# A change to a kernel

A Trainium2 kernel in raw Bass. Each change is traced through the code before it is run; then its result is given, and at the end why.

## The inputs

From the reference program:

~~~python
D_MODEL = 1024
BATCH = 1
SEQ = 512
DEPTH = 2
GRID_W = 64
CTX_LEN = 256
N_MIXERS = 2
N_SSD_LAYERS = (DEPTH + N_MIXERS - 1) // N_MIXERS
N_ATTN_LAYERS = DEPTH // N_MIXERS
EPS = 1e-6
SSD_EXPAND = 2
D_INNER = SSD_EXPAND * D_MODEL
SSD_HEADDIM = 64
SSD_HEADS = D_INNER // SSD_HEADDIM
SSD_GROUPS = 8
SSD_HPG = SSD_HEADS // SSD_GROUPS
D_STATE = 128
CONV_W = 5
SSD_CHUNK = 128
CONV_DIM = D_INNER + 2 * SSD_GROUPS * D_STATE
SSD_IN_DIM = 2 * D_INNER + 2 * SSD_GROUPS * D_STATE + 2 * SSD_HEADS
HEAD_DIM = 64
N_Q_HEADS = D_MODEL // HEAD_DIM
N_KV_HEADS = 4
Q_PER_KV = N_Q_HEADS // N_KV_HEADS
D_ATTN = N_Q_HEADS * HEAD_DIM
QKV_DIM = (N_Q_HEADS + 2 * N_KV_HEADS) * HEAD_DIM
ROPE_AXIS_DIM = HEAD_DIM // 2
ROPE_THETA = 10000.0
Q_BLOCK = 128
N_EXPERTS = 16
D_EXPERT = D_MODEL
EC_CAPACITY = 2
DEPTH_2 = 1
CHUNK = 64
N_MEM = 256
BRANCH_WIDTH = 512
N_BRANCH = 3
LRU_WIDTH = BRANCH_WIDTH
LRU_BLOCKS = 8
LRU_BLOCK = LRU_WIDTH // LRU_BLOCKS
CONV_WIDTH = 4
LRU_C = 8.0
def setup_inputs(seed=0):
    out = dict(first_inputs(seed))
    for name, value in second_inputs(seed + 1).items():
        if name != "x":
            out[name + "_2"] = value
    return out
def setup_inputs(seed=0):
    import zlib
    import numpy as np
    out = dict(_drawn_inputs(seed))
    spreads = {}
    factors = {'attn_q_norm_w': 8.0,
     'attn_k_norm_w': 8.0,
     'lru_b_a_2': 22.642,
     'lru_b_x_2': 8.0,
     'pool_scale_2': 4.909,
     'b_gate_2': 8.0,
     'g_mix_post_2': 3.454,
     'g_mem_pre_2': 4.44,
     'g_mem_kv_2': 2.959,
     'g_mem_post_2': 13.894,
     'g_ffn_pre_2': 11.422,
     'g_ffn_post_2': 22.021}
    for name, (base, spread) in spreads.items():
        noise = np.random.default_rng([zlib.crc32(name.encode()), seed]).standard_normal(out[name].shape)
        drawn = base * np.exp(spread * noise) if base else spread * noise
        out[name] = __import__('jax').numpy.asarray(drawn.astype(out[name].dtype))
    for name, factor in factors.items():
        out[name] = (out[name] * factor).astype(out[name].dtype)
    return out
~~~

## The kernel

This version passes the check below. Parts that the changes do not touch are left out, as marked.

~~~python
import itertools
from contextlib import ExitStack
import numpy as np
import concourse.bass as bass
from concourse import mybir
F32 = mybir.dt.float32
F32R = mybir.dt.float32r
BF16 = mybir.dt.bfloat16
ALU = mybir.AluOpType
ACT = mybir.ActivationFunctionType
AX = mybir.AxisListType
P = 128
D = 1024
KD = D // P
LAT, CTX = 512, 256
NL, NC = LAT // P, CTX // P
# ... lines 17 to 20 left out
DI = 2048
H = 32
HD = 64
G = 8
HPG = H // G
# ... lines 26 to 30 left out
E = 16
# ... lines 32 to 38 left out
SLOT = 4096
AREA = 34848
# ... lines 41 to 44 left out
PICK = (2 * LAT // E, 2 * CTX // E)
PICKS = sum(PICK)
# ... lines 47 to 61 left out
        self.ahead = self.done_ahead = 0
# ... lines 63 to 66 left out
        first, before = len(self.ends), self.marks
# ... lines 68 to 72 left out
        before, blocks_before, out = self.marks, self.blocks_p, []
        self.done_ahead, self.ahead = self.ahead, 0
# ... lines 75 to 114 left out
        self.ahead = len(blocks)
# ... lines 116 to 128 left out
    def load_to(self, sp, end):
        while self.loaded < min(end, self.limit):
            k = self.loaded
            if k >= SLOTS:
                for sem, count in self.ends[k - SLOTS]:
                    sp.wait_ge(sem, count)
            src = self.plan[k]
            sp.dma_start(self.view(k, src.shape[1], src.shape[2]), src).then_inc(self.landed[k % SLOTS], 16)
            self.loaded += 1
# ... lines 138 to 141 left out
        self.ins, self.layer, self.slots, self.landed = env.ins, layer, slots, landed
# ... lines 143 to 145 left out
    def load_to(self, sp, end):
        for n in range(self.loaded, min(end, CHUNKS * E)):
            e, c = divmod(n, CHUNKS)
            name, part = (("moe_w1", "moe_w3")[c % 2], c // 2) if c < 4 else ("moe_w2", c - 4)
            src = self.ins[name][self.layer, e][part * HALF:(part + 1) * HALF, :].rearrange("(k p) n -> p k n", p=P)
            if n >= len(self.slots):
                sp.wait_ge(*self.released(n - len(self.slots)))
            sp.dma_start(self.view(n), src).then_inc(self.landed[n % len(self.slots)], 16)
            self.loaded = n + 1
    def wait(self, eng, n):
        eng.wait_ge(self.landed[n % len(self.slots)], 16 * (n // len(self.slots) + 1))
class Stage:
    def __init__(self, env, base):
        self.env = env
# ... lines 160 to 162 left out
        self.bank = self.env.sem_banks[self.env.stage % 2]
# ... lines 164 to 172 left out
    def sbr(self, name, shape, dtype=F32R):
# ... lines 174 to 176 left out
    def sem(self, name):
        num = self.bank[self.n]
        self.n += 1
        return self.es.enter_context(self.env.nc.semaphore(f"{name}_{self.env.stage}", num))
# ... lines 181 to 189 left out
def carve(env, at, shape):
    size = int(np.prod(shape[1:]))
    assert at + size <= AREA
    v = env.area[0:shape[0], at:at + size]
    if len(shape) == 3:
        v = v.rearrange("p (a b) -> p a b", a=shape[1])
    elif len(shape) == 4:
        v = v.rearrange("p (a b c) -> p a b c", a=shape[1], b=shape[2])
    return v
def carve_r(env, name, at, shape, dtype=F32R):
# ... lines 200 to 221 left out
        loaded, masks, turned = st.sem("rows_loaded"), st.sem("masks_made"), st.sem("rows_turned")
# ... lines 223 to 235 left out
        ps = env.ps
# ... lines 237 to 289 left out
def col(env, name, i=0):
# ... lines 291 to 293 left out
    def __init__(self, env, st, chunks, banks, keep=()):
        self.env, self.chunks, self.banks, self.keep = env, chunks, banks, keep
# ... lines 296 to 300 left out
        self.summed, self.added, self.turned = st.sem("partials_summed"), st.sem("bias_added"), st.sem("mod_turned")
        self.filed, self.stored = st.sem("columns_filed"), st.sem("mod_stored")
# ... lines 303 to 310 left out
        for i, (layer, c) in enumerate(self.chunks):
# ... lines 312 to 323 left out
        env, bank = self.env, self.banks[0]
# ... lines 325 to 358 left out
        env, (layer, c) = self.env, self.chunks[i]
# ... lines 360 to 371 left out
        for i, (layer, c) in enumerate(self.chunks):
# ... lines 373 to 377 left out
class ModulateFours:
    def __init__(self, env, st, chunks, banks, keep=()):
        self.env, self.chunks, self.banks, self.keep = env, chunks, banks, keep
# ... lines 381 to 386 left out
        self.summed, self.added, self.turned = st.sem("fours_summed"), st.sem("bias_added"), st.sem("fours_turned")
        self.filed, self.stored, self.cleared = st.sem("columns_filed"), st.sem("mod_stored"), st.sem("rows_cleared")
# ... lines 389 to 397 left out
        for i, (layer, c) in enumerate(self.chunks):
# ... lines 399 to 411 left out
        env, bank = self.env, self.banks[0]
# ... lines 413 to 448 left out
    def file(self, dve, b):
        env = self.env
        dve.wait_ge(self.turned, b + 1)
        turned = env.ps[:, self.banks[1], :].rearrange("p (k r) -> p r k", r=P)
        for i in range(4):
            layer, c = self.chunks[4 * b + i]
# ... lines 455 to 465 left out
        for i, (layer, c) in enumerate(self.chunks):
# ... lines 467 to 469 left out
    def kept(self, sp):
        sp.wait_ge(self.stored, 16 * sum(c // 2 in self.keep for _, c in self.chunks))
def prologue(env, base, hT):
    ps, ring = env.ps, env.ring_
# ... lines 474 to 482 left out
        scaled, turned, out, high, low = (st.sem("rows_scaled"), st.sem("turned"), st.sem("features_out"), st.sem("high_parts"),
                                          st.sem("low_parts"))
# ... lines 485 to 570 left out
        mm = pe.matmul(out, a, b, start=start and n == 0, stop=stop and n == 2)
    return mm
def norm_turn(env, base, src, hT, groups, width=D, token_out=None, load=None, keep=None, ssd=False, ahead=(), first=None, tiled=False):
    parts = isinstance(hT, tuple)
    ps, ring = env.ps, env.ring_
    nt = sum(g[1] for g in groups)
    kd = width // P
    with Stage(env, base) as st:
# ... lines 579 to 588 left out
        scaled, turned = st.sem("rows_scaled"), st.sem("turned")
# ... lines 590 to 592 left out
        kept = st.sem("copy_kept")
# ... lines 594 to 769 left out
def ssd_project(env, t, base):
    ps, ring, ins = env.ps, env.ring_, env.ins
    nz, nx = DI // HALF, (DI + 2 * G * NS) // HALF
    ft = nx * 4
    with Stage(env, base) as st:
# ... lines 775 to 787 left out
        conv, silu, turned, filed = st.sem("convolved"), st.sem("activated"), st.sem("turned"), st.sem("filed")
# ... lines 789 to 804 left out
        g0 = 2 + NT * nz
# ... lines 806 to 838 left out
        def _(pe):
# ... lines 840 to 883 left out
            for f in range(ft):
# ... lines 885 to 887 left out
                for o, w_ in two_w:
                    if g >= g0 + 4:
                        pe.wait_ge(out, g - 3)
                    elif g == g0:
                        pe.wait_ge(out, g0)
# ... lines 893 to 914 left out
        def _(act):
# ... lines 916 to 933 left out
            for f in range(ft):
                if f >= 2:
                    act.wait_ge(conv, f - 1)
                for j, (o, m, at) in enumerate(((0, LAT, PADL), (LAT, CTX, LATP + PADL))):
                    g = g0 + 2 * f + j
                    act.wait_ge(ring.done, m0 + closed[g])
                    act.activation(pad[:, f % 2, at:at + m], ps[:, (g - g0) % 4, 0:m], ACT.Copy).then_inc(out, 1)
# ... lines 941 to 952 left out
        def _(dve):
# ... lines 954 to 979 left out
            for f in range(ft):
# ... lines 981 to 985 left out
                dve.wait_ge(out, g0 + 2 * f + 2)
# ... lines 987 to 991 left out
                for j in range(1, TAPS):
                    dve.drain()
                    last = dve.scalar_tensor_tensor(c, pad[:, f % 2, j:j + width], col(env, "ssd_conv_w", j * 32 + f), c,
                                                    ALU.mult, ALU.add)
                last.then_inc(conv, 1)
# ... lines 997 to 999 left out
def ssd_scan(env, t, base):
    ps = env.ps
    W = HPG * HD
# ... lines 1003 to 1020 left out
    with Stage(env, base) as st:
# ... lines 1022 to 1035 left out
        picks, blocks_ = st.sb("group_rows", [P, 2 * G]), st.sb("block_of_row", [P, HPG])
# ... lines 1037 to 1140 left out
        def _(act):
# ... lines 1142 to 1154 left out
            def exponentials(u):
# ... lines 1156 to 1160 left out
                for d in range(2):
                    act.wait_ge(bc_s, 2 * u + d + 1)
                    for h in range(HPG):
                        hh = d * H + g * HPG + h
                        last = act.activation(ex[:, u % 3, d, h * P:(h + 1) * P], spread_at(u, d)[:, h * P:(h + 1) * P], ACT.Exp,
                                              bias=nacum[:, c, hh:hh + 1])
                    last.then_inc(exp_s, 1)
            exponentials(0)
            exponentials(1)
            for n, (m, d, i, c, g) in enumerate(units):
                if n in nth:
                    exponentials(nth[n] + 2)
                elif n in slim_nth:
# ... lines 1174 to 1177 left out
                    for h in range(HPG):
                        w, hh = slice(h * HD, (h + 1) * HD), g * HPG + h
                        dst = t.y[:, c, hh * HD:(hh + 1) * HD] if d == 0 else ys[:, k % 2, w]
                        last = act.activation(dst, ps[:, 4 + n % 2, w], ACT.Copy, scale=ea[:, c, d * H + hh:d * H + hh + 1])
                    last.then_inc(slim_s, 1)
        @block.gpsimd
        def _(pool):
            pool.wait_ge(sums_v, 1)
            hv = lambda x: x.rearrange("p (h e) -> p h e", e=HD)
            def scale_x(m, g0, g1):
# ... lines 1188 to 1193 left out
                last = pool.tensor_tensor(hv(xde[:, m % 2, w]), hv(xs[:, m % 2, w]), sp_(de), ALU.mult)
                last.then_inc(xd_s, 1)
# ... lines 1196 to 1201 left out
            for n, (m, d, i, c, g) in enumerate(units):
                yv = t.y[:, c, g * W:(g + 1) * W]
                if skips(n):
# ... lines 1205 to 1208 left out
                    last = pool.tensor_tensor(hv(yv if fresh else dx), hv(xs[:, m % 2, g * W:(g + 1) * W]),
                                              dsk[:, g * HPG:(g + 1) * HPG].unsqueeze(2).broadcast_to([P, HPG, HD]), ALU.mult)
                    if not fresh:
# ... lines 1212 to 1214 left out
                        if d == 0 or c != steps[0][2]:
                            last = pool.tensor_tensor(yv, yv, dx, ALU.add)
                    last.then_inc(skip_s, 1)
# ... lines 1218 to 1286 left out
def project_add(env, base, X, hT, kd, gate=None, norm=None, load=None, out=None, ahead=None):
    ps, ring = env.ps, env.ring_
    nk = -(-kd // KD)
    with Stage(env, base) as st:
# ... lines 1291 to 1295 left out
        rooted, summed, stored = st.sem("rooted"), st.sem("rows_summed"), st.sem("rows_stored")
# ... lines 1297 to 1308 left out
        def _(sp):
# ... lines 1310 to 1315 left out
            if out is not None:
                for j in range(NL):
                    sp.wait_ge(summed, j + 1)
                    sp.dma_start(out[j * P:(j + 1) * P, :], X[:, j, :]).then_inc(stored, 16)
                sp.wait_ge(stored, 16 * NL)
# ... lines 1321 to 1391 left out
def project_add_turn(env, base, X, hT, kd, norm, parts, gain, ahead, keep=None, memory=None):
    ps, ring = env.ps, env.ring_
    with Stage(env, base) as st:
# ... lines 1395 to 1399 left out
        weighed, summed, kept = st.sem("first_halves_weighed"), st.sem("rows_summed"), st.sem("copy_kept")
        row_squared, row_eps, row_rooted = st.sem("rows_squared"), st.sem("rows_eps_in"), st.sem("rows_rooted")
        scaled, turned, high, parted = st.sem("rows_scaled"), st.sem("turned"), st.sem("high_parts"), st.sem("parts_made")
# ... lines 1403 to 1414 left out
        bank = (lambda k: (4, 5, 6, 7, 0, 1, 4, 5)[k]) if memory is not None else (lambda k: k)
# ... lines 1416 to 1421 left out
        def _(sp):
            sp.dma_start(spread, norm.partition_broadcast(P)).then_inc(row_in, 16)
            ring.load_to(sp, len(ring.ends) + SLOTS)
            if keep is not None:
                sp.wait_ge(summed, NL)
                sp.dma_start(keep.rearrange("t p d -> p t d"), X[:, 0:NL, :]).then_inc(kept, 16)
                sp.wait_ge(kept, 16)
# ... lines 1429 to 1486 left out
        def _(act):
# ... lines 1488 to 1495 left out
            def row_square(j):
                act.wait_ge(summed, j + 1)
                act.drain()
                act.activation(row_junk, X[:, j, :], ACT.Square, scale=float(D) ** -0.5, accum_out=ms[:, j:j + 1]).then_inc(row_squared, 1)
# ... lines 1500 to 1599 left out
def gate_out(env, base, y, rstd, parts, X, gates, load):
    ps, ring = env.ps, env.ring_
# ... lines 1602 to 1604 left out
    with Stage(env, base) as st:
# ... lines 1606 to 1609 left out
        eps_in, turned, high, low = st.sem("eps_in"), st.sem("banks_turned"), st.sem("high_parts"), st.sem("low_parts")
# ... lines 1611 to 1619 left out
        bank = lambda b: ps[:, 6 + b % 2, :]
# ... lines 1621 to 1704 left out
        def _(dve):
# ... lines 1706 to 1742 left out
            dve.wait_ge(rows_in, 16 * len(gates))
            dve.wait_ge(x_in, 16 * len(load))
            leave(0)
# ... lines 1746 to 1752 stand in the diff
    rows = 48 if nt == NL else 80
    rounds = PICK[0] // 8
    with Stage(env, nt * D) as st:
# ... lines 1756 to 1773 left out
        assert st.at <= top
        w_in, squared, eps_in, rooted = st.sem("router_in"), st.sem("squared"), st.sem("eps_in"), st.sem("rooted")
        inverse, stored, kept = st.sem("rstd_ready"), st.sem("rows_stored"), st.sem("sum_kept")
        scaled = st.sem("rows_scaled")
        turned, out_a, out_v = st.sem("turned"), st.sem("even_halves_out"), st.sem("odd_halves_out")
        router, shifted, logit = st.sem("router_ready"), st.sem("shift_summed"), st.sem("logits_done")
# ... lines 1780 to 1785 stand in the diff
        def _(sp):
            sp.dma_start(rw, env.ins["moe_router_w"][layer].rearrange("(k p) e -> p k e", p=P)).then_inc(w_in, 16)
            if nt > NL:
                sp.dma_start(env.sum_dram[layer][0:nt * P, :].rearrange("(t p) d -> p t d", p=P), X[:, 0:nt, :]).then_inc(kept, 16)
            start(sp)
            sp.wait_ge(stored, 16 * nt)
            if nt > NL:
                sp.wait_ge(kept, 16)
        @block.gpsimd
# ... lines 1795 to 1800 stand in the diff
                for h in range(2):
                    b = 2 * (i % 3) + h
                    if i >= 3:
# ... lines 1804 to 1850 left out
        def _(act):
            for i in range(nt):
# ... lines 1853 to 1856 left out
                act.activation(junk, X[:, i, :], ACT.Square, scale=float(D) ** -0.5, accum_out=ss[:, i:i + 1]).then_inc(squared, 1)
# ... lines 1858 to 1863 left out
            for i in range(nt):
                act.activation(rows_out[:, i, :], X[:, i, :], ACT.Copy, scale=rstd[:, i:i + 1]).then_inc(scaled, 1)
                act.wait_ge(scaled, i + 1)
                act.dma_start(env.xn_dram[layer][i * P:(i + 1) * P, :], rows_out[:, i, :]).then_inc(stored, 16)
        @block.vector
        def _(dve):
# ... lines 1870 to 1917 left out
            for u, (o, m) in enumerate(lists):
                last = dve.tensor_tensor(aff[:, :, 32 * u:32 * u + E], lg[:, o:o + m, :],
# ... lines 1920 to 1950 left out
            dve.scalar_tensor_tensor(change, first[0], float(-2 * P), second[0], ALU.add, ALU.subtract)
            dve.drain()
            dve.tensor_tensor(change, change, won, ALU.mult)
            dve.drain()
# ... lines 1955 to 1963 stand in the diff
            if nt > NL:
                for n in range(2):
                    dve.tensor_scalar(env.spots_c[n * r:(n + 1) * r, :], ps[n * r:(n + 1) * r, 1, 128 + 64:128 + 64 + E], 2.0,
                                      float(2 * LAT + n), ALU.mult, ALU.add)
                dve.tensor_copy(env.gates_c[:], ps[0:2 * r, 1, 224 + 64:224 + 64 + E])
def experts_columns(env, layer, X, nt, stream):
    ps, ring = env.ps, env.ring_
    L, R = PICK
    ctx = nt > NL
    segs = [(0, L)] + ([(L, R)] if ctx else [])
    S = sum(m for _, m in segs)
    with Stage(env, 0) as st:
        xg = st.sb("gathered", [P, KD * S])
# ... lines 1977 to 1980 left out
        if ctx:
            sc, gc = st.sb("context_silu", [2 * R, HALF]), st.sb("context_gate", [2 * R, HALF])
            hTc = st.sb("context_hidden_turned", [P, 4, 2 * R])
            yc = [st.sb(f"context_rows{i}", [2 * R, HALF]) for i in range(2)]
            odd, g2c = st.sb("odd_sums", [2 * R, HALF]), st.sb("context_row_gates", [2 * R, HALF])
        assert st.at <= AREA - 6 * SLOT
        gathered, added = env.gathered, env.added
# ... lines 1988 to 2009 stand in the diff
                sp.dma_start(g2[n * L:(n + 1) * L, :], env.mod_dram[layer, 0, cols].partition_broadcast(L)).then_inc(g2_in, 16)
                if ctx:
                    sp.dma_start(g2c[n * R:(n + 1) * R, :], env.mod_dram[layer, 1, cols].partition_broadcast(R)).then_inc(g2_in, 16)
            stream.load_to(sp, CHUNKS * E)
            for n in range(CHUNKS * E - len(stream.slots), CHUNKS * E):
                if n % len(stream.slots) in stream.ring_at:
# ... lines 2016 to 2019 left out
        def _(pool):
            at = lambda x, e: bass.IndirectOffsetOnAxis(ap=x[:, e:e + 1], axis=0)
            halves = env.sum_dram[layer].rearrange("t (n d) -> (t n) d", n=2)
            def gather(e):
                if e >= 2:
# ... lines 2025 to 2031 stand in the diff
                if e:
                    pool.wait_ge(added, a0 + a1 * e)
                pool.indirect_dma_start(out=halves, out_offset=at(env.spots, e), in_=y[e % 2], in_offset=None,
                                        compute_op=ALU.add).then_inc(added, 16)
                if ctx:
# ... lines 2037 to 2042 left out
        def _(pe):
# ... lines 2044 to 2047 left out
            def turn_gathered(e):
                pe.wait_ge(gathered[e % 2], g0 + 16 * (e // 2 + 1))
# ... lines 2050 to 2053 left out
            def inputs(e, c):
                n = CHUNKS * e + 2 * c
                stream.wait(pe, n)
                stream.wait(pe, n + 1)
                w = [stream.view(n), stream.view(n + 1)]
                def of_latents(i):
                    for k in range(4):
                        x = xg[:, (4 * c + k) * S:(4 * c + k) * S + L]
                        mm = groups((A, G)[i], L, [x] * 2, [w[i][:, k, half(q)] for q in range(2)], (c, k) == (0, 0), (c, k) == (1, 3))
                    return mm
                def of_contexts():
                    for k in range(4):
                        x = xg[:, (4 * c + k) * S + L:(4 * c + k + 1) * S]
# ... lines 2067 to 2091 stand in the diff
                if ctx:
                    pe.wait_ge(hc_s, e + 1)
                    for j in range(4):
                        tr = pe.transpose(ps[:, C, j * 2 * R:(j + 1) * 2 * R], sc[:, j * P:(j + 1) * P], env.ident[0:2 * R, 0:2 * R])
                    tr.then_inc(tc_s, 1)
                pe.wait_ge(h_s, e + 1)
# ... lines 2098 to 2104 left out
                for c in range(2):
                    stream.wait(pe, CHUNKS * e + 4 + c)
                    w = stream.view(CHUNKS * e + 4 + c)
                    if ctx:
# ... lines 2109 to 2112 left out
                        if c == 1:
                            mm.then_inc(z_s, 1)
                    pe.wait_ge(hT_s, e + 1)
                    for j in range(4):
                        mm = groups(Y, L, [hT[:, j, c * L:(c + 1) * L]] * 2, [w[:, j, half(n)] for n in range(2)],
                                    (c, j) == (0, 0), (c, j) == (1, 3))
                    mm.then_inc(read, 1)
        @block.scalar
# ... lines 2121 to 2127 stand in the diff
                                              scale=env.modc[:, 3, u, k:k + 1], bias=env.modc[:, 2, u, k:k + 1])
                    if k % 4 == 3:
                        last.then_inc(x_s, 1)
            gathered_out(0)
            for e in range(E):
                if ctx:
# ... lines 2134 to 2140 stand in the diff
                if e + 1 < E:
                    gathered_out(e + 1)
                if ctx:
                    act.wait_ge(z_s, e + 1)
# ... lines 2145 to 2157 stand in the diff
                    dve.tensor_copy(flat(hTc), ps[:, C, 0:8 * R]).then_inc(hTc_s, 1)
                if e >= 2:
                    dve.wait_ge(added, a0 + a1 * (e - 1))
                dve.wait_ge(read, 2 * e + 2)
                dve.scalar_tensor_tensor(y[e % 2], ps[:, Y, :], env.gates[:, e:e + 1], g2, ALU.mult, ALU.mult).then_inc(y_s, 1)
                if ctx:
# ... lines 2164 to 2167 left out
def experts_combined(env, layer, X, stream):
    ps, ring = env.ps, env.ring_
    L = PICK[0]
    with Stage(env, NL * D) as st:
        xg = st.sb("gathered", [P, KD * L])
        rows_in = [st.sb(f"gathered_rows{i}", [L, D]) for i in range(2)]
        h, hT = st.sb("hidden", [P, HALF]), st.sb("hidden_turned", [P, 4, 2 * L])
        y, g2 = st.sb("pair_rows", [P, 2, HALF]), st.sb("row_gates", [P, HALF])
        tokens_, spread = st.sb("token_numbers", [P, LAT]), st.sb("gates_at_tokens", [P, LAT])
        assert st.at <= AREA - 6 * SLOT
# ... lines 2178 to 2184 stand in the diff
        block = st.block()
        A, G, Y, T = 0, 1, 3, 5
        spare = (2, 4, 7)
# ... lines 2188 to 2194 stand in the diff
            sp.wait_ge(gathered[0], g0 + 16)
            for n in range(2):
                cols = slice(5 * D + n * HALF, 5 * D + (n + 1) * HALF)
                sp.dma_start(g2[n * L:(n + 1) * L, :], env.mod_dram[layer, 0, cols].partition_broadcast(L)).then_inc(g2_in, 16)
            stream.load_to(sp, CHUNKS * E)
            sp.wait_ge(*released(CHUNKS * E - CHUNKS * E % len(stream.slots)))
            sp.dma_start(env.norm_row, env.ins["final_norm_w"].partition_broadcast(P)).then_inc(weight_in, 16)
            for n in range(CHUNKS * E - len(stream.slots), CHUNKS * E):
                if n % len(stream.slots) in stream.ring_at:
                    sp.wait_ge(*released(n))
            ring.limit = env.moe_at[layer + 1]
            ring.load_to(sp, len(ring.ends) + SLOTS)
# ... lines 2207 to 2213 stand in the diff
                pool.indirect_dma_start(out=rows_in[e % 2], out_offset=None, in_=env.xn_dram[layer],
                                        in_offset=where).then_inc(gathered[e % 2], 16)
                if e == 1:
# ... lines 2217 to 2219 left out
        def _(pe):
# ... lines 2221 to 2224 left out
            def turn_gathered(e):
                pe.wait_ge(gathered[e % 2], g0 + 16 * (e // 2 + 1))
# ... lines 2227 to 2230 left out
            def inputs(e, c):
                n = CHUNKS * e + 2 * c
                stream.wait(pe, n)
                stream.wait(pe, n + 1)
                for i, bank in enumerate((A, G)):
                    w = stream.view(n + i)
# ... lines 2237 to 2245 stand in the diff
                for t in ts:
                    for n in range(2):
                        m = 8 * p + 2 * t + n
                        if m >= len(spare):
                            pe.wait_ge(summed, m - len(spare) + 1)
                        pe.matmul(ps[:, spare[m % len(spare)], :], spread[:, t * P:(t + 1) * P], y[:, n, :],
                                  start=True, stop=True).then_inc(mixed, 1)
            turn_gathered(0)
            for e in range(E):
                pe.wait_ge(x_s, 2 * e + 1)
# ... lines 2256 to 2258 left out
                pe.wait_ge(x_s, 2 * e + 2)
# ... lines 2260 to 2266 left out
                pe.wait_ge(h_s, e + 1)
# ... lines 2268 to 2272 left out
                for c in range(2):
                    stream.wait(pe, CHUNKS * e + 4 + c)
# ... lines 2275 to 2279 left out
                    mm.then_inc(read, 1)
            mix(E // 2 - 1, range(NL))
        @block.scalar
        def _(act):
            def gathered_out(e):
                act.wait_ge(turned, e + 1)
                for k in range(KD):
                    last = act.activation(xg[:, k * L:(k + 1) * L], ps[:, T + k // 4, k % 4 * L:(k % 4 + 1) * L], ACT.Identity,
                                          scale=env.modc[:, 3, 0, k:k + 1], bias=env.modc[:, 2, 0, k:k + 1])
                    if k % 4 == 3:
# ... lines 2290 to 2296 stand in the diff
                if e + 1 < E:
                    gathered_out(e + 1)
        @block.vector
        def _(dve):
# ... lines 2301 to 2307 left out
            dve.wait_ge(g2_in, 32)
            for e in range(E):
                p, r = e // 2, e % 2 * L
# ... lines 2311 to 2317 stand in the diff
                rows = slice(r, r + L)
                spot = dve.tensor_scalar(spread[rows, :], tokens_[rows, :], env.tokens[rows, e:e + 1], env.gates[rows, e:e + 1],
                                         ALU.is_equal, ALU.mult)
                if r:
                    spot.then_inc(spread_s, 1)
                dve.wait_ge(read, 2 * e + 2)
                for n in range(2):
                    out = slice(n * L, (n + 1) * L)
                    last = dve.tensor_tensor(y[rows, n, :], ps[out, Y, :], g2[out, :], ALU.mult)
                last.then_inc(y_s, 1)
            add(E // 2 - 1, range(NL))
def expert_stream(env, layer):
# ... lines 2330 to 2335 left out
        slots, ring_at = area[:3] + ring[:1] + area[4:5] + ring[1:] + parts + area[3:4] + area[5:], (3, 5, 6)
    stream = Stream(env, layer, slots, env.streamed[layer])
    stream.ring_at = ring_at
# ... lines 2339 to 2345 stand in the diff
        experts_combined(env, layer, X, stream)
def project(env, base, jobs, mix=None):
    ps, ring = env.ps, env.ring_
# ... lines 2349 to 2454 left out
ALL_K = slice(0, KD)
# ... lines 2456 to 2467 left out
    ps = env.ps
# ... lines 2469 to 2474 left out
        turned, pT_a, pT_v = st.sem("heads_turned"), st.sem("turned_copied_by_act"), st.sem("turned_copied_by_dve")
# ... lines 2476 to 2479 left out
        both = lambda n: ps[:, 2 * (n % 2):2 * (n % 2) + 2, 0:keys(n)]
# ... lines 2481 to 2573 left out
    ps = env.ps
# ... lines 2575 to 2580 left out
        turned, pT_a = st.sem("turned"), st.sem("turned_copied_by_act")
# ... lines 2582 to 2675 left out
    ps = env.ps
# ... lines 2677 to 2684 left out
        inverse, turned = st.sem("inverses_ready"), st.sem("banks_turned")
# ... lines 2686 to 2840 left out
def project_qkv(env, base, X, mc, q, kv, h, qT, kT, halved):
    ps, ins, ring = env.ps, env.ins, env.ring_
# ... lines 2843 to 2845 left out
    with Stage(env, base) as st:
# ... lines 2847 to 2854 left out
        turned, out_a, out_v = st.sem("turned"), st.sem("turned_copied_by_act"), st.sem("turned_copied_by_dve")
# ... lines 2856 to 2862 left out
        spare = lambda u: ps[:, 6 + u % 2, :]
# ... lines 2864 to 2874 left out
        g0 = [0, NT, NT + NL]
# ... lines 2876 to 3007 left out
        def _(act):
# ... lines 3009 to 3011 left out
            def square(i):
                act.wait_ge(back[i], 16)
                act.drain()
                act.activation(sq[:, 0:D], X[:, i, :], ACT.Square, scale=float(D) ** -0.5, accum_out=ms[:, i:i + 1]).then_inc(row_squared, 1)
# ... lines 3016 to 3018 left out
            def features_out(i):
                for b in range(2):
# ... lines 3021 to 3024 left out
                    for k in range(4):
                        w = slice(k * P, (k + 1) * P)
                        last = act.activation(whole[:, u % 2, w], spare(u)[:, w], ACT.Identity, scale=mc(1, v)(4 * b + k), bias=mc(0, v)(4 * b + k))
                    last.then_inc(modulated, 1)
# ... lines 3029 to 3049 left out
            for j, (dst, a, nt) in enumerate(jobs):
# ... lines 3051 to 3059 left out
                for t in range(nt):
                    marks += 1
                    act.wait_ge(ring.done, marks)
                    act.activation(dst[:, t, a:a + HALF], ps[:, (g0[j] + t) % 6, :], ACT.Copy).then_inc(left, 1)
# ... lines 3064 to 3166 left out
class Gates:
    def __init__(self, env, st, h, chunks, banks, bufs, gs=None):
        ring = env.ring_
        self.env, self.h, self.chunks, self.banks, self.bufs = env, h, chunks, banks, bufs
        self.n = 4 * len(chunks)
        self.gs = st.sb("gates", [P, bufs, LAT]) if gs is None else gs
        self.ready, self.stored = st.sem("gates_ready"), [st.sem(f"gates{i}_stored") for i in range(bufs)]
# ... lines 3174 to 3193 left out
    def sigmoid(self, act, u):
        dg, n = self.chunks[u // 4] // 3, self.chunks[u // 4] % 3
        act.wait_ge(self.env.ring_.done, self.m0 + u + 1)
        if u >= self.bufs:
            act.wait_ge(self.stored[u % self.bufs], 16 * (u // self.bufs))
# ... lines 3199 to 3201 left out
    def store(self, sp):
        ring = self.env.ring_
        for u in range(self.n):
# ... lines 3205 to 3207 left out
            sp.dma_start(self.env.gate_dram[4 * self.chunks[u // 4] + u % 4, :, :], self.gs[:, u % self.bufs, :]) \
                .then_inc(self.stored[u % self.bufs], 16)
        ring.load_to(sp, len(ring.ends) + SLOTS)
        for stored in self.stored:
            sp.wait_ge(stored, 16 * self.n // self.bufs)
def recurrence(env, base, wg, ua, softplus, gate, yT, h, chunks, vT, v, wi):
    ps, ins = env.ps, env.ins
# ... lines 3215 to 3220 left out
        turned = st.sem("values_turned")
# ... lines 3222 to 3289 left out
def index_masks(env, base, qi, ki, wi, mask, pooled, yT, r, h, chunks):
    ps = env.ps
    heads, chunk, top_k = 8, 64, 128
    with Stage(env, base) as st:
        both = st.sb("scores_and_left_to_pick", [P, 2, 2, LAT])
        sc, work = both[:, 0], both[:, 1]
        top = st.sb("top8", [P, 8])
# ... lines 3297 to 3299 left out
        logit, relu, used = st.sem("logits"), st.sem("relu_done"), st.sem("relu_used")
# ... lines 3301 to 3330 left out
        def _(act):
            def relus(a, b):
                for n in range(a, b):
                    t = n // heads
                    act.wait_ge(logit, n + 1)
                    if n >= 4:
                        act.wait_ge(used, n - 3)
# ... lines 3338 to 3379 left out
def merge(env, base, branches, acc, merged, memory):
    ps, ring = env.ps, env.ring_
    with Stage(env, base) as st:
        gs = st.sb("gates", [P, 2, 4, LAT])
        tmp = st.sb("gated", [P, 2, LAT])
        used = st.sem("ups_used")
# ... lines 3386 to 3482 left out
def ffn_hidden(env, base, h, a):
    ps, ring = env.ps, env.ring_
    tiles = FF // P
    sizes = [min(4, tiles - 4 * c) for c in range(-(-tiles // 4))]
    with Stage(env, base) as st:
        sg = st.sb("silu_gate", [P, 4, LAT])
        whole = st.sbr("hidden", [P, 2, LAT], F32)
        act_s, used = st.sem("silu_done"), st.sem("ups_used")
# ... lines 3491 to 3538 left out
def build(nc, ins, out):
    env = Env()
    env.nc, env.ins, env.out, env.stage, env.col_at = nc, ins, out, 0, {}
    def dram(name, shape):
        return nc.dram_tensor(name, shape, F32).ap()
    env.mod_dram = dram("mod_rows_dram", (2, 2, 6 * D))
    env.gate_dram = dram("gate_dram", (24, P, LAT))
    env.rows_dram = dram("rows_dram", (NL, P, D))
    env.xn_dram = [dram(f"normed_rows{i}", (n, D)) for i, n in enumerate((TOK, LAT))]
    env.sum_dram = [dram(f"summed_rows{i}", (n, D)) for i, n in enumerate((TOK, LAT))]
    env.z_dram = dram("z_dram", (NT, P, DI))
    env.x_dram = dram("x_dram", (NT, P, DI))
    env.b_dram = dram("b_dram", (NT, P, G * NS))
    env.bt_dram = dram("bt_dram", (P, G, TOK))
    env.ct_dram = dram("ct_dram", (P, G, TOK))
    def kview(w, cols):
        return w[:, cols].rearrange("(k p) n -> p k n", p=P)
    with ExitStack() as es:
        sb = lambda name, shape: es.enter_context(nc.sbuf_tensor(name, shape, F32))
        env.tiles, env.area_at = 0, -(-nc.sbuf_base // 32) * 32
        env.area = sb("area", [P, AREA])
        env.ring = sb("ring", [P, SLOTS, SLOT])
        env.parts_at = -(-nc.sbuf_base // 32) * 32
        env.parts = sb("weight_parts", [P, 2, CUTS * CUT])
        env.hi = nc.alloc_sbuf_tensor_at("weights_high", [P, CUTS, CUT], F32R, offset=env.parts_at)
        env.lo = nc.alloc_sbuf_tensor_at("weights_low", [P, CUTS, CUT], F32R, offset=env.parts_at + 4 * CUTS * CUT)
        env.cols = sb("param_columns", [P, 3 * P])
        env.ident, env.ones, env.iota = sb("identity", [P, P]), sb("ones", [P, P]), sb("iota", [P, 16])
        env.picks = es.enter_context(nc.sbuf_tensor("picked_rows", [PICKS, E], mybir.dt.uint32))
        env.gates, env.gates_c = sb("picked_gates", [P, E]), sb("picked_context_gates", [2 * PICK[1], E])
# ... lines 3569 to 3582 left out
        env.streamed = [[es.enter_context(nc.semaphore(f"layer{n}_chunk{i}_landed")) for i in range(SLOTS + 2 + 6)] for n in range(2)]
        env.gathered = [es.enter_context(nc.semaphore(f"{n}_rows_gathered")) for n in ("even", "odd")]
        env.added = es.enter_context(nc.semaphore("expert_rows_added"))
# ... lines 3586 to 3650 left out
        top, rstd = NT * D + NT * 2 * DI, carve(env, AREA - 8, [P, NT])
# ... lines 3652 to 3657 left out
        top = AREA - 3 * SLOT - KD * LAT
# ... lines 3659 to 3672 left out
        stream = expert_stream(env, 1)
# ... lines 3674 to 3677 left out
        norm_turn(env, 3 * NLD, X, hp, [(0, NL, lambda k: col(env, "g_mix_pre_2", k), None)],
                  ahead=[(ALL_K, tile(f)) for f in range(2)], first=env.norm_row, tiled=True)
# ... lines 3680 to 3769 left out
~~~

## The check

Each version is built for the chip and then run in the instruction-level simulator with its race detector on. The run must end, and the outputs must be finite and agree with the reference within bounds. A version can fail by a data race, a semaphore race, a deadlock, NaN or inf, wrong values, a read of memory that it has not written, or a refusal by the build. The simulator fills memory that was never written with NaN and refuses most reads of bytes that still belong to an earlier tile. The race detector takes semaphore waits and drains, with what follows from them, as order. Queue order serves between TensorE's matmuls and transposes, except in the row-tile case below; on another engine it does not order a compute instruction's write after an earlier compute instruction's read, whatever the distance. It also counts as data races, when nothing orders them, two engines on one PSUM bank and 32-partition quadrant, reads included; two matmuls from different row tiles of one tiling mode into one bank and quadrant; and two Pool instructions in which different Q7 cores both read or both write the same 16 partitions, the cores being counted from each operand's start partition. A wait on an engine's compute instruction covers its earlier compute instructions. Most reads of SBUF or PSUM bytes last written under another tensor's name are refused, padding included.

## Change 1, to the kernel above

~~~diff
--- before.py
+++ after.py
@@ -1746,7 +1746,7 @@
             for m in range(pairs + CUTS - 1, 2 * pairs):
                 cut_low(m)
             leave(1)
-def dispatch(env, layer, X, nt, start, top):
+def dispatch(env, layer, X, nt, start, top, first_rows):
     ps = env.ps
     segs = [(0, NL)] + ([(NL, NC)] if nt > NL else [])
     lists = [(0, 2), (2, 2)] + ([(NL, NC)] if nt > NL else [])
@@ -1780,6 +1780,7 @@
         centred, exped, cleared, aff_s = st.sem("centred"), st.sem("exp_done"), st.sem("affinities_cleared"), st.sem("aff_ready")
         padded, sums, sums_out = st.sem("router_padded"), st.sem("quarters_summed"), st.sem("quarters_out")
         by_expert, picked, by_slot = st.sem("aff_turned"), st.sem("picks_ready"), st.sem("picks_turned")
+        listed = st.sem("row_lists_ready")
         block = st.block()
         parts = [(0, 6, 0, NL)] + ([(1, 0, 0, NC)] if nt > NL else [])
         @block.sync
@@ -1795,6 +1796,13 @@
         def _(pool):
             pool.memset(rws, 0.0).then_inc(padded, 1)
             pool.memset(aff, -1.0).then_inc(cleared, 1)
+            pool.wait_ge(stored, 16 * nt)
+            if nt > NL:
+                pool.wait_ge(kept, 16)
+            pool.wait_ge(listed, 1)
+            n = first_rows.shape[0]
+            pool.indirect_dma_start(out=first_rows, out_offset=None, in_=env.xn_dram[layer],
+                                    in_offset=bass.IndirectOffsetOnAxis(ap=env.picks[0:n, 0:1], axis=0)).then_inc(env.gathered[0], 16)
         @block.tensor
         def _(pe):
             def turn(i):
@@ -1955,9 +1963,10 @@
             place = token if nt > NL else env.tokens[:]
             dve.scalar_tensor_tensor(place, second[0], float(2 * P), change, ALU.add, ALU.add)
             dve.drain()
-            dve.tensor_copy(env.picks[0:m, :], place[0:m, :])
+            last = dve.tensor_copy(env.picks[0:m, :], place[0:m, :])
             if nt > NL:
-                dve.tensor_scalar(env.picks[m:PICKS, :], ps[0:r, 1, 128 + 64:128 + 64 + E], float(LAT), None, ALU.add)
+                last = dve.tensor_scalar(env.picks[m:PICKS, :], ps[0:r, 1, 128 + 64:128 + 64 + E], float(LAT), None, ALU.add)
+            last.then_inc(listed, 1)
             for n in range(2 if nt > NL else 0):
                 dve.tensor_scalar(env.spots[n * m:(n + 1) * m, :], place[n * m:(n + 1) * m, :], 2.0, float(n), ALU.mult, ALU.add)
             dve.tensor_tensor(env.gates[:], first[1], second[1], ALU.max)
@@ -1988,22 +1997,21 @@
         g0, a0, a1 = layer * 16 * (E // 2), layer * 32 * E, 32 if ctx else 16
         turned, x_s = st.sem("gathered_turned"), st.sem("gathered_ready")
         used, read = st.sem("inputs_used"), st.sem("outputs_used")
-        a_s, c_s, z_s = st.sem("latent_a_done"), st.sem("context_sums_done"), st.sem("context_rows_done")
+        c_s, z_s = st.sem("context_sums_done"), st.sem("context_rows_done")
         sa_s, sc_s, h_s, hc_s = st.sem("silu_done"), st.sem("context_silu_done"), st.sem("hidden_done"), st.sem("context_hidden_done")
         t_s, tc_s, hT_s, hTc_s = st.sem("hidden_turned"), st.sem("contexts_turned"), st.sem("hidden_ready"), st.sem("contexts_ready")
         odd_s, y_s, yc_s = st.sem("odd_sums_out"), st.sem("rows_ready"), st.sem("context_rows_ready")
-        g2_in = st.sem("row_gates_in")
+        g2_in, first_s = st.sem("row_gates_in"), st.sem("first_upper_half_ready")
         block = st.block()
         A, G, C, Y, Z, T = range(6)
         half = lambda n: slice(n * HALF, (n + 1) * HALF)
         def released(n):
             e, c = divmod(n, CHUNKS)
-            return (used, 2 * e + c // 2 + 1) if c < 4 else (read, 2 * e + c - 3)
+            return (used, 4 * e + c + 1) if c < 4 else (read, 2 * e + c - 3)
         stream.released = released
         @block.sync
         def _(sp):
-            for n in range(2):
-                sp.wait_ge(gathered[n], g0 + 16)
+            sp.wait_ge(gathered[0], g0 + 16)
             stream.load_to(sp, len(stream.slots) - 3)
             for n in range(2):
                 cols = slice(5 * D + n * HALF, 5 * D + (n + 1) * HALF)
@@ -2025,7 +2033,6 @@
                     pool.wait_ge(turned, e - 1)
                 pool.indirect_dma_start(out=rows_in[e % 2], out_offset=None, in_=env.xn_dram[layer],
                                         in_offset=at(env.picks[0:S, :], e)).then_inc(gathered[e % 2], 16)
-            gather(0)
             gather(1)
             for e in range(E):
                 pool.wait_ge(y_s, e + 1)
@@ -2067,25 +2074,24 @@
                         mm = groups(C, R, [x] * 4, [w[i][:, k, half(q)] for i in range(2) for q in range(2)], (c, k) == (0, 0), (c, k) == (1, 3))
                     return mm
                 if c == 0:
-                    of_latents(0)
-                    mm = of_latents(1)
+                    mm = of_latents(0)
                     if ctx:
                         mm = of_contexts()
+                    mm.then_inc(used, 1)
                 else:
                     if ctx:
                         of_contexts().then_inc(c_s, 1)
-                    of_latents(0).then_inc(a_s, 1)
-                    mm = of_latents(1)
-                mm.then_inc(used, 1)
+                    of_latents(0).then_inc(used, 1)
+                of_latents(1).then_inc(used, 1)
             turn_gathered(0)
             for e in range(E):
-                pe.wait_ge(x_s, 2 * e + 1)
+                pe.wait_ge(x_s, max(2 * e, 1))
                 if e:
                     pe.wait_ge(hT_s, e)
                     if ctx:
                         pe.wait_ge(hTc_s, e)
                 inputs(e, 0)
-                pe.wait_ge(x_s, 2 * e + 2)
+                pe.wait_ge(*((x_s, 2 * e + 1) if e else (first_s, 1)))
                 inputs(e, 1)
                 if e + 1 < E:
                     turn_gathered(e + 1)
@@ -2121,7 +2127,7 @@
         def _(act):
             def gathered_out(e):
                 act.wait_ge(turned, e + 1)
-                for k in range(KD):
+                for k in range(KD if e else 4):
                     for u, (o, m) in enumerate(segs):
                         a = k % 4 * S + o
                         last = act.activation(xg[:, k * S + o:k * S + o + m], ps[:, T + k // 4, a:a + m], ACT.Identity,
@@ -2134,7 +2140,7 @@
                     act.wait_ge(c_s, e + 1)
                     act.activation(gc, ps[2 * R:4 * R, C, :], ACT.Copy)
                     act.activation(sc, ps[0:2 * R, C, :], ACT.Silu).then_inc(sc_s, 1)
-                act.wait_ge(a_s, e + 1)
+                act.wait_ge(used, 4 * e + 3)
                 act.activation(sa, ps[:, A, :], ACT.Silu).then_inc(sa_s, 1)
                 act.wait_ge(t_s, e + 1)
                 act.activation(flat(hT), ps[:, G, :], ACT.Copy).then_inc(hT_s, 1)
@@ -2145,13 +2151,20 @@
                     act.activation(odd, ps[2 * R:4 * R, Z, :], ACT.Copy).then_inc(odd_s, 1)
         @block.vector
         def _(dve):
+            dve.wait_ge(turned, 1)
+            for k in range(4, KD):
+                for u, (o, m) in enumerate(segs):
+                    a = k % 4 * S + o
+                    last = dve.tensor_scalar(xg[:, k * S + o:k * S + o + m], ps[:, T + k // 4, a:a + m], env.modc[:, 3, u, k:k + 1],
+                                             env.modc[:, 2, u, k:k + 1], ALU.mult, ALU.add)
+            last.then_inc(first_s, 1)
             dve.wait_ge(g2_in, a1 * 2)
             for e in range(E):
                 if ctx:
                     dve.wait_ge(sc_s, e + 1)
                     dve.tensor_tensor(sc, sc, gc, ALU.mult).then_inc(hc_s, 1)
                 dve.wait_ge(sa_s, e + 1)
-                dve.wait_ge(used, 2 * (e + 1))
+                dve.wait_ge(used, 4 * (e + 1))
                 dve.tensor_tensor(h, ps[:, G, :], sa, ALU.mult).then_inc(h_s, 1)
                 if ctx:
                     dve.wait_ge(tc_s, e + 1)
@@ -2178,7 +2191,7 @@
         gathered, g0 = env.gathered, layer * 16 * (E // 2)
         turned, x_s = st.sem("gathered_turned"), st.sem("gathered_ready")
         used, read = st.sem("inputs_used"), st.sem("outputs_used")
-        a_s, sa_s, h_s = st.sem("a_done"), st.sem("silu_done"), st.sem("hidden_done")
+        sa_s, h_s = st.sem("silu_done"), st.sem("hidden_done")
         t_s, hT_s, y_s = st.sem("hidden_turned"), st.sem("hidden_ready"), st.sem("rows_ready")
         numbered, spread_s, mixed, summed = st.sem("tokens_numbered"), st.sem("gates_spread"), st.sem("pair_mixed"), st.sem("rows_summed")
         g2_in, weight_in = st.sem("row_gates_in"), st.sem("norm_row_in")
@@ -2188,7 +2201,7 @@
         half = lambda n: slice(n * HALF, (n + 1) * HALF)
         def released(n):
             e, c = divmod(n, CHUNKS)
-            return (used, 2 * e + c // 2 + 1) if c < 4 else (read, 2 * e + c - 3)
+            return (used, 4 * e + c + 1) if c < 4 else (read, 2 * e + c - 3)
         stream.released = released
         @block.sync
         def _(sp):
@@ -2207,7 +2220,7 @@
             sp.wait_ge(weight_in, 16)
         @block.gpsimd
         def _(pool):
-            for e in range(E):
+            for e in range(1, E):
                 if e >= 2:
                     pool.wait_ge(turned, e - 1)
                 where = bass.IndirectOffsetOnAxis(ap=env.picks[0:L, e:e + 1], axis=0)
@@ -2237,9 +2250,7 @@
                     for k in range(4):
                         x = xg[:, (4 * c + k) * L:(4 * c + k + 1) * L]
                         mm = groups(bank, x, [w[:, k, half(q)] for q in range(2)], (c, k) == (0, 0), (c, k) == (1, 3))
-                    if (c, i) == (1, 0):
-                        mm.then_inc(a_s, 1)
-                mm.then_inc(used, 1)
+                    mm.then_inc(used, 1)
             def mix(p, ts):
                 pe.wait_ge(spread_s, p + 1)
                 pe.wait_ge(y_s, 2 * p + 2)
@@ -2290,7 +2301,7 @@
                         last.then_inc(x_s, 1)
             gathered_out(0)
             for e in range(E):
-                act.wait_ge(a_s, e + 1)
+                act.wait_ge(used, 4 * e + 3)
                 act.activation(h, ps[:, A, :], ACT.Silu).then_inc(sa_s, 1)
                 act.wait_ge(t_s, e + 1)
                 act.activation(flat(hT), ps[:, G, :], ACT.Copy).then_inc(hT_s, 1)
@@ -2311,7 +2322,7 @@
                 if e and r == 0:
                     add(p - 1, (0, 1))
                 dve.wait_ge(sa_s, e + 1)
-                dve.wait_ge(used, 2 * (e + 1))
+                dve.wait_ge(used, 4 * (e + 1))
                 dve.tensor_tensor(h, ps[:, G, :], h, ALU.mult).then_inc(h_s, 1)
                 if e and r == 0:
                     add(p - 1, (2, 3))
@@ -2339,7 +2350,8 @@
     return stream
 def moe(env, layer, X, nt, stream):
     ahead, spare = (5, 4) if nt > NL else (SLOTS + 7, 5)
-    dispatch(env, layer, X, nt, lambda sp: stream.load_to(sp, ahead), AREA - spare * SLOT)
+    first_rows = carve(env, (0 if nt > NL else NL * D) + KD * (PICKS if nt > NL else PICK[0]), [PICKS if nt > NL else PICK[0], D])
+    dispatch(env, layer, X, nt, lambda sp: stream.load_to(sp, ahead), AREA - spare * SLOT, first_rows)
     if nt > NL:
         experts_columns(env, layer, X, nt, stream)
     else:
~~~

### Trace

1. The hunks in order.
- `dispatch` takes `first_rows`.
- It adds one semaphore, `listed`.
- Its Pool block waits on `stored`, `kept` and `listed`, then gathers expert 0's rows into `first_rows`, incrementing `env.gathered[0]` by 16.
- The last `env.picks` write increments `listed`.
- `experts_columns` drops `a_s` and adds `first_s`. `released` counts `used` four times per expert, and SP waits for `gathered[0]` alone.
- `gather(0)` goes. The order of the matmul groups on banks 0, 1 and 2 changes, and so do the `x_s` waits.
- ACT evacuates only k 0..3 for expert 0. DVE evacuates k 4..7 from bank 6.
- `experts_combined` gets the same `used` count, and its Pool loop starts at 1.
- `moe` carves `first_rows`.

2. Sizes. `PICK = (64, 32)` and `PICKS = 96`. In layer 0 `first_rows` is `carve(env, 0 + 8*96, [96, 1024])`, area elements 768..1791 on partitions 0..95. In layer 1 it is 4096 + 8*64 = 4608..5631 on partitions 0..63. Do the expert stages read expert 0 from there? In `experts_combined` the base is `NL * D` = 4096, xg takes KD*L = 512, and `rows_in` is next, so buffer 0 starts at 4608 if `st.sb` carves in order. In `experts_columns` xg takes 768 from 0; the `rows_in` line is in 1977 to 1980, left out. Nothing printed contradicts 768.

3. Is the DRAM source complete? ACT issues nt DMAs, each `.then_inc(stored, 16)`. Pool waits `stored, 16 * nt`: 96 in layer 0, 64 in layer 1. Each total is the full sum, so no partial completion can meet it. The indices come from `env.picks[0:n, 0:1]`, with n = 96 or 64. DVE writes rows 0..63 and then, for layer 0, rows 64..95; `last` is the later write, and a wait on it covers the earlier one. The Pool queue issues SWDGE, which the Trainium skill gives as the path for indirect transfers.

4. Layer 0: what may still use 768..1791 during dispatch? If X lies at 0, as the stage base `nt * D` = 6144 suggests, these bytes are X tiles 0 and 1. ACT reads X for the squares and for `rows_out`; each store follows `act.wait_ge(scaled, i + 1)`, so `stored` at 96 covers all of that. SP's copy of X to `sum_dram` is covered by `kept` 16, which Pool waits for only when nt > NL, the case in which it exists. The PE turns feed router logits, affinities and picks, hence `listed`. Afterwards `experts_columns` starts at base 0 and accumulates into `sum_dram`, so X in SBUF is not needed. Ordered.

5. Layer 1: 4608..5631 lies inside dispatch's own stage, which starts at 4096. Could a dispatch tile there be live when the gather lands? Everything leading to `picks` precedes `listed`, and the squares and `rows_out`, with its stores, precede `stored`. What remains is DVE work after `listed`. For nt = NL that is `dve.tensor_tensor(env.gates[:], first[1], second[1], ALU.max)`, as the spots loop runs zero times and the context lines are skipped. At most one of these operands may be in PSUM, so at least one is an SBUF tile. Its address is set in lines 1756 to 1773 or later, left out. If it lay in offsets 512..1535 of the stage, there would be a race. The printed lines do not place it there. This stays an open risk, not a finding.

6. Does the write order with Pool's own memsets hold? `rws` and `aff` are signalled by `padded` and `cleared`, used on the way to the affinities, so the path to `listed` covers them even if they overlap. X in layer 1 ends at 4096 and is untouched.

7. `env.gathered[0]`. Before: e = 0, 2, ..., 14, eight increments of 16, 128 per layer. After: one in dispatch and seven in the expert block, again 128. `g0` is 0 and then 128. Gather 2 waits `turned, 1`, which follows PE's wait for g0 + 16, so the increments cannot mix. In `experts_columns` SP no longer waits for `gathered[1]`. SP reads neither row buffer, and PE still waits for `gathered[e % 2]` itself. `gather(1)` fills the other buffer with no pending reader.

8. `x_s` in `experts_columns`. Expert 0 gives one increment (k = 3). Expert 1 gives values 2 and 3, expert 2 gives 4 and 5, expert 15 gives 30 and 31. PE waits `max(2*e, 1)`: 1, 2, 4, ..., 30. The second wait is `first_s` 1 for e = 0, then 2e+1: 3, 5, ..., 31. Every value matches the half it guards.

9. The new DVE evacuation. DVE waits `turned, 1` and reads bank T + 1 = 6; ACT reads bank 5. PE may meanwhile run `inputs(0, 0)` into banks 0, 1 and 2. No bank is shared. Columns for k = 4..7 are k % 4 * 96 + o, up to 384, inside the 512 of a bank. xg[384:768] is DVE's and xg[0:384] is ACT's. `tensor_scalar` with two fp32 `[P, 1]` scalars and one PSUM tensor is legal, and multiply then add gives the same affine as scale and bias. Could `turn_gathered(1)` overwrite bank 6 early? PE issues it after `inputs(0, 1)`, behind `first_s`. ACT's upper-half write for expert 1 waits `turned, 2`, which also follows `first_s`. The write-write pair is ordered.

10. `used` in `experts_columns`. Expert e: c = 0 gives 4e+1 after latents(0) and contexts, then 4e+2 after latents(1). c = 1 does contexts first, then 4e+3 and 4e+4. `released` for chunk 0 asks 4e+1. Contexts read both chunks 0 and 1, and sit before the increment, so chunk 0 is free; chunk 1 asks 4e+2, later. Chunk 2 asks 4e+3, after contexts and latents(0). Chunk 3 asks 4e+4. Expert 7: 29, 30, 31, 32. Expert 15: 61..64.

11. Do the moved groups disturb accumulation? Banks A, G and C are 0, 1 and 2, and start flags clear only their own bank, so interleaving whole groups is harmless. PE's waits on `hT_s` and `hTc_s` still stand before all three. ACT's `used, 4 * e + 3` is exactly the old `a_s` point; DVE's `used, 4 * (e + 1)` is the end of latents(1), before its read of bank G.

12. `experts_combined`. The increment sits inside the loop over i, so (c, i) gives 4e+1..4e+4, matching ACT at 4e+3 and DVE at 4e+4. `x_s` keeps two per expert, as `gathered_out` is unchanged there. The Pool loop from 1 still runs the `e == 1` branch. The final ring waits use `released` per chunk, and each follows the reads of that very chunk. Hidden lines could hold another `a_s` or `used` wait; none is printed.

13. Deadlock at dispatch? Pool issues its memsets before the new waits and has nothing after the gather. No printed dispatch wait depends on the gather. `listed` is the 25th printed semaphore of that stage; the bank length is in a left-out line, so a build refusal cannot be settled.

14. Weighing: no printed line shows a fault. The riskiest new access is the layer 1 gather into 4608..5631 inside dispatch's live stage; `pool.wait_ge(listed, 1)` with `stored` closes all but the last DVE read, whose tile is not printed. The forecast is a pass, with a data race there as the main alternative.

Verdict before the run: it passes the check (chance of passing: 77 in 100).

### Result

The version passed the check.

## Why change 1 passed

A near version failed with a data race:

~~~text
PsumBankConflict: PSUM bank conflict (core 0): Activation READ(ps) and the earlier DVE READ(ps) both use PSUM bank 5, partitions 0-31, and nothing orders them: the earlier instruction is DVE instruction #774 and engine Activation is only synchronized with DVE instructions through #770.
[cut]
~~~

From that version to this one (the hunks that bear on the fault; one other is left out):

~~~diff
--- before.py
+++ after.py
@@ -2086,7 +2086,5 @@
             turn_gathered(0)
             for e in range(E):
-                pe.wait_ge(x_s, 2 * e + 1)
-                if ctx and e == 0:
-                    pe.wait_ge(xc_s, 1)
+                pe.wait_ge(x_s, max(2 * e, 1))
                 if e:
                     pe.wait_ge(hT_s, e)
@@ -2094,7 +2092,5 @@
                         pe.wait_ge(hTc_s, e)
                 inputs(e, 0)
-                pe.wait_ge(x_s, 2 * e + 2)
-                if ctx and e == 0:
-                    pe.wait_ge(xc_s, 2)
+                pe.wait_ge(*((x_s, 2 * e + 1) if e else (first_s, 1)))
                 inputs(e, 1)
                 if e + 1 < E:
@@ -2132,6 +2128,6 @@
             def gathered_out(e):
                 act.wait_ge(turned, e + 1)
-                for k in range(KD):
-                    for u, (o, m) in enumerate(segs if e else segs[0:1]):
+                for k in range(KD if e else 4):
+                    for u, (o, m) in enumerate(segs):
                         a = k % 4 * S + o
                         last = act.activation(xg[:, k * S + o:k * S + o + m], ps[:, T + k // 4, a:a + m], ACT.Identity,
@@ -2156,12 +2152,11 @@
         @block.vector
         def _(dve):
-            if ctx:
-                dve.wait_ge(turned, 1)
-                for k in range(KD):
-                    a = k % 4 * S + L
-                    last = dve.tensor_scalar(xg[:, k * S + L:(k + 1) * S], ps[:, T + k // 4, a:a + R], env.modc[:, 3, 1, k:k + 1],
-                                             env.modc[:, 2, 1, k:k + 1], ALU.mult, ALU.add)
-                    if k % 4 == 3:
-                        last.then_inc(xc_s, 1)
+            dve.wait_ge(turned, 1)
+            for k in range(4, KD):
+                for u, (o, m) in enumerate(segs):
+                    a = k % 4 * S + o
+                    last = dve.tensor_scalar(xg[:, k * S + o:k * S + o + m], ps[:, T + k // 4, a:a + m], env.modc[:, 3, u, k:k + 1],
+                                             env.modc[:, 2, u, k:k + 1], ALU.mult, ALU.add)
+            last.then_inc(first_s, 1)
             dve.wait_ge(g2_in, a1 * 2)
             for e in range(E):
~~~

The place most likely to break is expert 0's evacuation of the turned rows, now shared by two engines that wait only for `turned` 1. With `T` = 5, the column blocks for k 0..3 lie in bank 5 and those for k 4..7 in bank 6. `for k in range(KD if e else 4)` keeps ACT in bank 5, and `for k in range(4, KD)` keeps DVE in bank 6.

The near version split by segment. ACT read the latent columns and DVE the context columns of every k, so both read banks 5 and 6 with nothing between them. Its message names an Activation read and a DVE read of bank 5. These are likely `gathered_out(0)` and the `tensor_scalar` loop with `a = k % 4 * S + L`. Disjoint columns do not help. The rule is in the message and in the Trainium skill's page on PSUM: two engines on one bank and 32-partition quadrant collide, reads included.

PE takes the matching order from `x_s` 1 for the lower half and `first_s` 1 for the upper. Its later `turn_gathered(1)` therefore follows both evacuations. ACT's later read of bank 6 waits for `turned` 2, behind `first_s`. The skill page's measurements say that such colliding reads mostly return wrong data on trn2; this kernel on a chip is not run.

The trace in hindsight. Step 9 decided it: ACT in bank 5, DVE in bank 6, and the expert 1 transposes behind `first_s`. Step 8's recount holds: expert 0 adds one to `x_s`, expert 1 brings it to 2 and 3, expert 15 to 30 and 31. 

Steps 2, 4 and 5 leaned on left-out lines for the row buffer in `experts_columns`, the place of X, and the tile read by DVE after `listed` in layer 1. Step 6 leaned on unseen waits for `padded` and `cleared`. The pass settles that no race or foreign read arises from these in the simulator, and that the extra semaphore of step 13 fits.

To carry over. When the evacuation of PSUM is divided between two engines that start on the same wait, check that the split falls on bank (or quadrant) boundaries, because two reads of disjoint columns in one bank and quadrant still collide.
